# A change to a kernel

A Trainium2 kernel in raw Bass. Each change is traced through the code before it is run; then its result is given, and at the end why.

## The inputs

From the reference program:

~~~python
D_MODEL = 2048
BATCH = 1
SEQ = 1024
DEPTH = 1
DEC_BATCH = 1
DEC_SEQ = 64
PAST_LEN = 256
CHUNK = 64
E_POOL = 1024
N_POOL_GROUPS = 4
POOL_GROUP = E_POOL // N_POOL_GROUPS
POOL_WINDOWS = (2, 4, 8, 16)
POOL_BUF = max(POOL_WINDOWS) - 1
E_CONV = 1024
CONV_WIDTH = 3
CONV_BUF = CONV_WIDTH - 1
SPLIT_SIZES = (E_POOL, E_POOL, E_CONV, E_CONV, E_CONV, E_CONV, D_MODEL, D_MODEL)
IN_COLS = sum(SPLIT_SIZES)
SPLIT_IDX = tuple(int(i) for i in np.cumsum(SPLIT_SIZES)[:-1])
EPS = 1e-6
kernel_name = 'hybrid_pool_shortconv_gated_stream_step'
_drawn_inputs = setup_inputs
def setup_inputs(seed: int = 0) -> dict:
    key = jax.random.key(seed)
    ks = jax.random.split(key, 14)
    f32 = jnp.float32
    return {
        'x_prompt': jax.random.normal(ks[0], (BATCH, SEQ, D_MODEL), f32),
        'x_sample': jax.random.normal(ks[1], (DEC_BATCH, DEC_SEQ, D_MODEL), f32),
        'state_pool': jax.random.normal(ks[2], (DEPTH, DEC_BATCH, POOL_BUF, E_POOL), f32),
        'state_conv': jax.random.normal(ks[3], (DEPTH, DEC_BATCH, CONV_BUF, E_CONV), f32),
        'norm_g': 1.0 + 0.02 * jax.random.normal(ks[4], (DEPTH, D_MODEL), f32),
        'w_in': jax.random.normal(ks[5], (DEPTH, D_MODEL, IN_COLS), f32) * D_MODEL ** -0.5,
        'b_gate': 0.02 * jax.random.normal(ks[6], (DEPTH, 2 * D_MODEL), f32),
        'w_pool_mix': jax.random.normal(ks[7], (DEPTH, N_POOL_GROUPS, POOL_GROUP, POOL_GROUP), f32) * POOL_GROUP ** -0.5,
        'pool_scale': 1.0 + 0.02 * jax.random.normal(ks[8], (DEPTH, E_POOL), f32),
        'w_conv': jax.random.normal(ks[9], (DEPTH, CONV_WIDTH, E_CONV), f32) * CONV_WIDTH ** -0.5,
        'w_proj_pool': jax.random.normal(ks[10], (DEPTH, E_POOL, D_MODEL), f32) * E_POOL ** -0.5,
        'w_proj_conv': jax.random.normal(ks[11], (DEPTH, E_CONV, D_MODEL), f32) * E_CONV ** -0.5,
        'w_out': jax.random.normal(ks[12], (DEPTH, D_MODEL, D_MODEL), f32) * D_MODEL ** -0.5,
        'final_norm_g': 1.0 + 0.02 * jax.random.normal(ks[13], (D_MODEL,), f32),
    }
def setup_inputs(seed=0):
    import zlib
    import numpy as np
    out = dict(_drawn_inputs(seed))
    spreads = {}
    factors = {}
    for name, (base, spread) in spreads.items():
        noise = np.random.default_rng([zlib.crc32(name.encode()), seed]).standard_normal(out[name].shape)
        drawn = base * np.exp(spread * noise) if base else spread * noise
        out[name] = __import__('jax').numpy.asarray(drawn.astype(out[name].dtype))
    for name, factor in factors.items():
        out[name] = (out[name] * factor).astype(out[name].dtype)
    return out
~~~

## The kernel

This version passes the check below. Parts that the changes do not touch are left out, as marked.

~~~python
from contextlib import ExitStack
import concourse.bass as bass
from concourse import mybir
F32 = mybir.dt.float32
F32R = mybir.dt.float32r
ALU = mybir.AluOpType
ACT = mybir.ActivationFunctionType
P = 128
EPS = 1e-6
WINDOWS = (2, 4, 8, 16)
def bass_hybrid_stream_step(nc, x_prompt, x_sample, state_pool, state_conv, norm_g, w_in, b_gate,
                            w_pool_mix, pool_scale, w_conv, w_proj_pool, w_proj_conv, w_out,
                            final_norm_g, y_prompt, y_sample, new_pool_prompt, new_conv_prompt,
                            new_pool_sample, new_conv_sample):
    _, SEQ, D = x_prompt.shape
# ... lines 16 to 21 left out
    HALO = POOL_BUF + CONV_BUF
    TOK = SEQ + DEC
    TH = TOK // 2
    HC = TH // 2
# ... lines 26 to 28 left out
    KQ = 4
    NG = E // GROUP
    R = 4
    AH = SEQ // 2
# ... lines 33 to 36 left out
    NQ = 7
    TARGET = ((0, 0), (1, 1), (0, 1), (0, 1), (1, 1), (0, 0), (1, 0))
    XA, ZA, V, BG, CG, ZB, GA = (k * NG for k in range(7))
    GB = GA + 2 * NG
    ORDER, KIND = [], []
# ... lines 42 to 50 left out
    NOUT = D // (2 * P)
    H0, H1, YA, YB, M0, M1 = range(6)
# ... lines 53 to 59 stand in the diff
        return max(ph for ph in range(4) if FIRST[ph] <= g)
    def is_partial(g):
        return phase(g) == H1
    NC = 2
    SLOT0 = NC * NQ - 4 * NC
    CLASSIC = ((0, 0), (1, 0), (2, 1), (3, 1), (0, 2), (1, 2), (2, 3), (3, 3))
    COUPLED = [FIRST[ph + 1] - 2 for ph in (H0, H1, YA, YB)]
# ... lines 67 to 81 stand in the diff
        if s >= NC * NQ:
            return 8 * NC + s - NC * NQ + 1
        g, i = divmod(s - SLOT0, 4)
        return 8 * g + 4 + i + 1
    def split_of_slot(n):
        return n - SLOT0 + 1
    def sums_of(g, q):
# ... lines 89 to 95 stand in the diff
        del RAW_BEFORE[2 * a + 3]
# ... lines 97 to 102 stand in the diff
        RAW_TILE[m] = m if m < 3 else RAW_TILE[RAW_BEFORE[m]] if m in RAW_BEFORE else RAW_X
        RAW_COUNT[m] = 1 + sum(RAW_TILE[k] == RAW_TILE[m] for k in range(m))
    def operands_of(ph, o):
        return NQ * (ph - 1) + o + 1
    ACT_Q = (0, 1, 2, 6)
    act_count, dve_count = {}, {}
# ... lines 109 to 118 stand in the diff
        ph = phase(g)
        if ph in (H0, H1):
            return (g - (ph == H1)) % 3
        return (g - FIRST[ph] + 1) % 2
    def position(g):
        ph = phase(g)
# ... lines 125 to 127 left out
    stored_after, n_stored = {}, [0, 0, 0]
    for g in range(NP):
        ph, j = phase(g), position(g)
# ... lines 131 to 135 left out
        stored_after[g] = n_stored[ring(g)]
    with ExitStack() as ctx:
        def sem(name):
            return ctx.enter_context(nc.semaphore(name))
        def tile(name, shape, dt=F32):
            return ctx.enter_context(nc.sbuf_tensor(name, [P, *shape], dt))
        OPS_B = NQ * KQ * 2 * TH * 4
        PB_B = 2 * TOK * 4
        XE_N = POOL_BUF + SEQ + POOL_BUF + DEC
        U_N = CONV_BUF + SEQ + CONV_BUF + DEC
        XE_B = -(-2 * XE_N * 4 // 32) * 32
        DS_B = 2 * 2 * HC * 4
        XE0 = OPS_B
        PB0 = XE0 + XE_B
        WS0 = PB0 + 3 * PB_B
        DS0 = WS0 + XE_B
# ... lines 152 to 160 left out
        def at(name, offset, shape, dt=F32):
            n = 4
            for k in shape:
                n *= k
            assert offset + n <= ARENA, name
            return nc.alloc_sbuf_tensor_at(name, [P, *shape], dt, offset=base + offset)
        ops = at("ops", 0, [NQ, KQ, 2, TH], F32R)
# ... lines 168 to 180 left out
        ma = [at(f"ma{c}", DS0 + c * TOK * 4, [TOK]) for c in range(2)]
        so = at("so", DS0, [E])
# ... lines 183 to 188 stand in the diff
              for t, (place, t0) in enumerate(((0, 0), (0, 1), (5, 0), (5, 1), (6, 0), (3, 0), (3, 1), (1, 0), (1, 1)))]
        h1raw = at("h1raw", 2 * OP_B, [3, KQ, TOK])
        assert 2 * D * 4 <= OP_B == KQ * TOK * 4
# ... lines 192 to 202 left out
        hi = at("hi", HI0, [R, KQ * P], F32R)
        lo = at("lo", LO0, [R, KQ * P], F32R)
        sb = at("sb", SB0, [3, KQ * P])
# ... lines 206 to 243 left out
        gates = nc.dram_tensor("gates", (4 * NG, P, 2, TOK), F32, kind="Internal").ap()
        part_a = nc.dram_tensor("part_a", (NOUT, P, 2, TOK), F32, kind="Internal").ap()
# ... lines 246 to 251 stand in the diff
        def in_couple(g):
# ... lines 253 to 258 stand in the diff
            k = third if q in (1, 3) else other if q == 5 else chain
            if g < NC:
                k = (s - SLOT0) % 2
            return k
        def psum(s):
            return ps[bank(s)][:, :, 0:HC]
        def out_tile(g):
            return pb_first if g == 0 else pb_second if g == 1 else pb[ring(g)]
        def target(s):
            g, q = pair_of(s)
            c, th = TARGET[q]
            if g < NC:
# ... lines 271 to 276 stand in the diff
            yield 0, k * HC + POOL_BUF, n
            if n < HC:
# ... lines 279 to 281 left out
        def f32(a):
            return a.bitcast(F32)
# ... lines 284 to 300 left out
        first_hi = sem("first_hi")
# ... lines 302 to 307 stand in the diff
        w_lo = sem("w_lo")
        product_done = sem("product_done")
        act_drained = sem("act_drained")
        dve_drained = sem("dve_drained")
# ... lines 312 to 315 left out
        tb_made = sem("tb_made")
        tb_stored = sem("tb_stored")
        pb_landed = [sem(f"pb_landed{k}") for k in range(3)]
        pb_stored = [sem(f"pb_stored{k}") for k in range(3)]
# ... lines 320 to 385 left out
        def raw_pair(m):
            return raw_tile(m).rearrange("p (kt c) -> p kt c", c=2 * P)
        def raw_block(g, c, h):
# ... lines 389 to 399 stand in the diff
            return True, sums_of(g, q), sb_of(g, q)
        EARLY = -(-TH // P)
        TURNS = ((0, 0), (0, 1), (1, 0), (1, 1), (2, 0), (3, 0), (4, 0), (2, 1), (3, 1), (5, 0), (6, 0), (4, 1),
                 (7, 0), (8, 0), (5, 1), (6, 1), (7, 1), (8, 1))
        TURNED = {e: i + 1 for i, e in enumerate(TURNS)}
# ... lines 405 to 411 stand in the diff
            return y_prompt[0, t * P:(t + 1) * P, :] if t < SEQ // P else y_sample[0]
# ... lines 413 to 438 stand in the diff
            elif in_couple(g):
                both = a + 13, a + 15
# ... lines 441 to 450 stand in the diff
        REST_TILE = (3, 0, 3, 1)
# ... lines 452 to 462 left out
        REST_USE = (0, 6, 5, 7)
        USES = 8
# ... lines 465 to 521 left out
        FIRST_SUMS = ((T1, B12, B11), (T2, B22, T1), (T3, B22, B12), (T4, B21, T2))
        FIRST_OPS = ((0, B11), (5, B21), (6, B12), (3, B22), (1, T1), (2, T2), (4, T3), (6, T4))
        NF = len(FIRST_OPS)
# ... lines 525 to 529 left out
        stored_before = {}
# ... lines 531 to 539 left out
        def where(kind, i):
            return FIRST[H1] + [j for j in range(NIN) if KIND[j] == kind][i]
        def wait_product_drained(eng, s):
            if s in act_count:
                eng.wait_ge(act_drained, act_count[s])
            else:
                eng.wait_ge(dve_drained, dve_count[s])
        def wait_pair_stored(eng, g):
            eng.wait_ge(pb_stored[ring(g)], stored_after[g])
        def wait_x_split(eng, ph):
            eng.wait_ge(w_lo, split_of_slot(SLOT[COUPLED[ph] + 1, 6]))
# ... lines 551 to 562 left out
        def _(sp):
            def load_weights(m):
                if m >= 2 * NP:
                    return
# ... lines 567 to 573 stand in the diff
                        wait_x_split(sp, ph - 1)
                elif m >= 3:
                    before = RAW_BEFORE[m]
                    g, h = divmod(before, 2)
                    if g < NC:
# ... lines 579 to 584 stand in the diff
            def load_partial(g):
                j = position(g)
                before = g - 3
                kind, i = (KIND[j - 3], (j - 3 - CONV0) // 4) if j >= 3 else (None, 0)
                if j < 3:
                    sp.wait_ge(pb_stored[ring(g)], stored_after[g - 4])
                elif kind == "xa":
                    sp.wait_ge(dve_drained, dve_count[SLOT[before, 6]])
# ... lines 593 to 601 left out
            def load_operand(ph, o):
# ... lines 603 to 607 left out
                if o in waiting[ph]:
# ... lines 609 to 615 left out
                    dst = waiting[ph][o][:, :, :]
                else:
                    sp.wait_ge(product_done, done_of(SLOT[FIRST[ph] - 1, o]))
                    dst = ops_raw[o][:, :, 1, :]
                sp.dma_start(dst, opq[ph][:, SOURCE[o], :, :]).then_inc(ops_landed[o], 16)
            def load_blocks(kt):
                if kt == 0:
                    sp.wait_ge(h1_stored, 64)
                    sp.wait_ge(first_lo, NF)
                else:
                    sp.wait_ge(tb_made, 4 * kt)
                sp.dma_start(tb_in[:, :, :], opq[H1][:, 0:4, kt, :]).then_inc(tb_landed, 16)
# ... lines 628 to 692 left out
            for m in range(1, 2 * NC + 3):
                load_weights(m)
            for s in range(NC * NQ, NS):
# ... lines 696 to 703 stand in the diff
                if q == 0:
                    if ph == H1 and j < CONV0 and j % 4 == 1:
# ... lines 706 to 709 left out
                if r is not None and r >= 2:
                    i, c = NOUT - 1, {10: 0, 12: 1}.get(r, -1)
                if ph in (YA, YB) and 0 <= c < 2:
# ... lines 713 to 726 stand in the diff
                    load_t(0)
                if r == 6:
                    sp.wait_ge(product_done, done_of(SLOT[NP - 1, 1]))
                    load_out_weights(0, A00)
                if r == 8:
                    sp.wait_ge(product_done, done_of(SLOT[NP - 1, 2]))
                    load_out_weights(0, A10)
                if r == 10:
                    sp.wait_ge(product_done, done_of(SLOT[NP - 1, 3]))
                    load_t(1)
                if r == 12:
                    sp.wait_ge(product_done, done_of(SLOT[NP - 1, 4]))
# ... lines 739 to 799 left out
        def _(pool):
# ... lines 801 to 808 left out
            for i, w in enumerate(WINDOWS):
                for t in range(w - 1):
                    each = nc.gpsimd.memset(ratio[:, i, t:t + 1], w / (t + 1))
# ... lines 812 to 827 left out
            for i in (0, 2, 1, 3):
                kq, th = divmod(i, 2)
                wait_copied(pool, TURNED[EARLY - 1, 1] if th == 0 else len(TURNS))
                pool.dma_start(opq[H1][:, i, :, :], h1raw[:, 2 * kq, :, th * TH:(th + 1) * TH]).then_inc(h1_stored, 16)
            def store_sums(e):
                _, ph, kt = SUMS[e]
                pool.wait_ge(tb_made, 4 * e + 4)
                pool.dma_start(opq[ph][:, 4:8, kt, :], ts[ph][:, :, :]).then_inc(tb_stored, 16)
            def store_blocks(g, ph, kt):
                n = TH if ph < M0 else AH
                own = pb[ring(g)]
                pool.dma_start(opq[ph][:, 0, kt, :], own[:, 0, 0:n]).then_inc(pb_stored[ring(g)], 16)
                store_sums([(p, k) for _, p, k in SUMS].index((ph, kt)))
# ... lines 841 to 846 stand in the diff
                    wait_product_drained(pool, SLOT[g, q])
            def store_pair(g):
# ... lines 849 to 851 left out
                if ph == H0:
                    whole_pair(g)
                    pool.dma_start(part[j], out_tile(g)[:, :, :].rearrange("p c t -> p (c t)")).then_inc(pb_stored[k], 16)
                if ph == H1 and KIND[j] == "gate":
                    i = ORDER[j] - GA
                    pool.wait_ge(gate_made, 2 * [x for x in range(NIN) if KIND[x] == "gate"].index(j) + 2)
                    pool.dma_start(gates[i], pb[k][:, :, :]).then_inc(pb_stored[k], 16)
# ... lines 859 to 893 left out
            for s in range(NC * NQ, NS):
# ... lines 895 to 907 left out
                if q == 4 and ph == H1 and CONV0 < j <= GB0 and (j - CONV0) % 4 == 0:
# ... lines 909 to 914 stand in the diff
            store_low(0)
            store_last_pair(NP - 2)
# ... lines 917 to 932 left out
        def _(pe):
            def terms(b, w_slot, operand, weights, halves, fresh):
                for w, half in ((hi, 0), (hi, 1), (lo, 0)):
                    if w is lo:
                        pe.wait_ge(w_lo, weights)
                    elif half == 0:
                        pe.wait_ge(w_hi, weights)
                    if w is hi and halves is not None:
                        pe.wait_ge((halves[0], halves[1])[half], halves[2])
                    for kt in range(KQ):
                        for c in (0, 1):
                            mm = nc.tensor.matmul(ps[b][:, c, 0:HC], w[:, w_slot, kt * P:(kt + 1) * P],
                                                  operand[:, kt, half, c * HC:(c + 1) * HC],
                                                  start=fresh and kt == 0 and w is hi and half == 0,
                                                  stop=kt == KQ - 1 and w is lo, skip_group_check=not fresh)
                mm.then_inc(product_done, 1)
            def first_product(g, i):
# ... lines 950 to 956 left out
                if i in (0, 1) and g > 0:
                    wait_product_drained(pe, SLOT0 + 4 * g + i - 2)
# ... lines 959 to 967 stand in the diff
                        wait_product_drained(pe, NC * NQ - 2)
                    elif q == 1:
                        wait_copied(pe, len(TURNS))
                    else:
                        wait_product_drained(pe, NC * NQ - 1)
                elif q not in (0, 1, 5):
                    wait_product_drained(pe, SLOT[g, q - 2])
                elif q == 5 and in_couple(g):
                    wait_product_drained(pe, SLOT[g, 3])
                elif g - 1 in COUPLED:
                    if q == 0:
                        wait_product_drained(pe, SLOT[g - 2, 6])
                    elif ph == H1:
                        pe.wait_ge(ya_made, 4 * NG)
                    elif ph == YA:
                        pe.wait_ge(states_copied, 1)
                    elif ph == YB:
                        wait_product_drained(pe, SLOT[FIRST[YB] - 1, 5])
                elif after_couple:
                    wait_product_drained(pe, {0: SLOT[g - 2, 6], 1: SLOT[g - 2, 5], 5: SLOT[g - 1, 6]}[q])
                else:
                    wait_product_drained(pe, SLOT[g - 1, {0: 5, 1: 3, 5: 6}[q]])
                halves = None
                if g == NC:
                    halves = (first_hi, first_lo, (1, 5, 6, 4, 7, 2, 8)[q])
                elif ph > H0 and j == 0:
                    halves = (ops_hi, ops_lo, operands_of(ph, q))
                terms(bank(s), s % R, ops[:, q], split_of_slot(s), halves, q in (0, 1, 5))
# ... lines 996 to 1073 left out
            def mix(i, k):
# ... lines 1075 to 1080 left out
                for jb in range(2):
                    for kt in range(2):
                        for w, half in ((mix_hi, 0), (mix_hi, 1), (mix_lo, 0)):
                            mm = nc.tensor.matmul(ps[3][:, jb, 0:HC], w[:, kt, jb * P:(jb + 1) * P],
# ... lines 1085 to 1087 left out
            def turn_states():
# ... lines 1089 to 1091 left out
                for k in range(KE):
                    mm = nc.tensor.transpose(flat[3][0:2 * HALO, k * P:(k + 1) * P], tails[:, k, :], ident[:, :])
# ... lines 1094 to 1108 left out
            for s in range(NC * NQ, NS):
                g, q = AT_SLOT[s]
                ph, j = phase(g), g - FIRST[phase(g)]
                if ph == H1 and j < CONV0 and j % 4 == 3 and q >= 3:
# ... lines 1113 to 1119 stand in the diff
                else:
                    m_rest(p, q - NQ)
        @block.scalar
        def _(act):
            def split_hi(n):
# ... lines 1125 to 1127 left out
                if n >= SLOT0 + R:
                    act.wait_ge(product_done, done_of(n - R))
                if is_sum:
                    act.wait_ge(s_made, k)
# ... lines 1132 to 1140 stand in the diff
                        act.wait_ge(pb_stored[ring(g)], stored_before[g])
                    if g == NC:
                        act.wait_ge(first_lo, NF)
                if s == SLOT0:
                    act.wait_ge(row_squared, TT)
                if s == SLOT0 + 4:
                    act.wait_ge(t_made, 2)
                    act.wait_ge(first_lo, 5)
                if g < NC:
                    act.wait_ge(product_done, 8 * ((s - SLOT0) // 4) + (3, 4, 7, 8)[(s - SLOT0) % 4])
# ... lines 1151 to 1414 left out
            for s in range(NC * NQ, NS):
                g, q = AT_SLOT[s]
# ... lines 1417 to 1422 stand in the diff
                    input_sigmoid(INPUT_DONE[s], 1)
                if ph == H1:
                    input_post(j, q)
                if ph == YA and j == 1 and q == 2:
                    act.wait_ge(states_turned, 1)
                    nc.scalar.copy(so[0:2 * HALO, :], flat[3][0:2 * HALO, 0:E]).then_inc(states_copied, 1)
# ... lines 1429 to 1455 left out
        def _(dve):
            def split_lo(n):
                if n >= NS:
                    return
# ... lines 1460 to 1469 stand in the diff
                        dve.wait_ge(raw_landed[RAW_TILE[k]], 16 * RAW_COUNT[k])
                    a, b, op = raw_block(g, 1, 0), raw_block(g, 1, 1), ALU.add
                elif q == 2:
                    dve.wait_ge(s_made, sums_of(g, 1))
                    a, b, op = sb_of(g, 1), raw_block(g, 0, 0), ALU.subtract
                elif q == 3:
                    dve.wait_ge(s_made, sums_of(g, 2))
                    a, b, op = raw_block(g, 0, 1), sb_of(g, 2), ALU.subtract
# ... lines 1478 to 1486 stand in the diff
                    if q == 0 and is_kept(g - 1):
                        dve.wait_ge(act_drained, act_count[SLOT[g - 1, 6]])
                        dve.wait_ge(dve_drained, dve_count[SLOT[g - 1, 5]])
                    elif q == 0:
                        dve.wait_ge(pb_landed[ring(g)], landed_after[g])
                    if q in (3, 4, 5):
                        dve.wait_ge(dve_drained, dve_count[SLOT[g, (2, 1, 0)[q - 3]]])
                else:
                    dve.wait_ge(act_drained, act_count[SLOT[g, (2, 1, 0)[q - 3]]])
                dve.wait_ge(product_done, done_of(s))
                if phase(g) == H1 and KIND[g - FIRST[H1]] == "xa" and q >= 3:
                    b = bank(s)
                    src = pb[ring(g)]
                    for k, b0, n in ((0, 0, HC), (1, 0, HC)) if th == 0 else \
# ... lines 1501 to 1503 left out
                        each = nc.vector.tensor_tensor(xe[:, c, e0:e0 + n], ps[b][:, k, b0:b0 + n],
# ... lines 1505 to 1512 left out
            def first_operand_sum(k):
                dst, one, other = FIRST_SUMS[k]
# ... lines 1515 to 1936 left out
            for s in range(NC * NQ, NS):
                g, q = AT_SLOT[s]
                ph, j = phase(g), g - FIRST[phase(g)]
# ... lines 1940 to 1945 stand in the diff
                    block_sums(SUMS_AT[s], (0, 1))
                if s - 1 in SUMS_AT:
# ... lines 1948 to 1970 left out
def kernel(**inputs):
# ... lines 1972 to 1977 left out
    for name in _INS:
        a = _np.ascontiguousarray(inputs[name])
        arrays[f"in_{name}_dram"] = a
        args.append(nc.dram_tensor(f"in_{name}_dram", a.shape, _mybir.dt.from_np(a.dtype), kind="ExternalInput").ap())
# ... lines 1982 to 1986 left out
    for i, shape in enumerate(outs):
        args.append(nc.dram_tensor(f"out_{i}_dram", tuple(shape), _mybir.dt.float32, kind="ExternalOutput").ap())
# ... lines 1989 to 1991 left out
~~~

## The check

Each version is built for the chip and then run in the instruction-level simulator with its race detector on. The run must end, and the outputs must be finite and agree with the reference within bounds. A version can fail by a data race, a semaphore race, a deadlock, NaN or inf, wrong values, a read of memory that it has not written, or a refusal by the build. The simulator fills memory that was never written with NaN and refuses most reads of bytes that still belong to an earlier tile.

## Change 1, to the kernel above

~~~diff
--- before.py
+++ after.py
@@ -53,7 +53,6 @@
     SIZES = (NIN, NIN, NOUT, NOUT)
     FIRST = [sum(SIZES[:ph]) for ph in range(5)]
     NP = FIRST[4]
-    NS = NQ * NP
     CONV0 = 4 * NG
     GB0 = 8 * NG
     def phase(g):
@@ -67,15 +66,27 @@
     TURN = ((0, 0), (0, 1), (0, 2), (1, 0), (0, 3), (1, 1), (0, 4), (1, 2), (0, 5), (1, 3), (0, 6), (1, 4), (1, 5),
             (1, 6))
     assert all(a % 2 == 0 for a in COUPLED)
-    AT_SLOT = {}
+    QUAD0 = 10
+    QUADS = range(QUAD0, COUPLED[H0], 2)
+    L0, L1, L2, L3, L4, L5, L6 = range(NQ, 2 * NQ)
+    QUAD_TURN = ((0, 0), (0, L0), (0, 1), (0, L1), (0, 2), (0, L2), (0, 3), (0, L3), (0, 4), (0, L4), (0, L5), (1, 0),
+                 (0, L6), (1, 1), (1, 2), (1, 3), (1, 4))
+    assert (COUPLED[H0] - QUAD0) % 2 == 0
+    AT_SLOT, BASE = {}, {}
+    n_slots = NC * NQ
     for g in range(NC, NP):
-        for q in range(NQ):
-            if g in COUPLED:
-                for k in (q, NQ + q):
-                    AT_SLOT[NQ * g + k] = (g + TURN[k][0], TURN[k][1])
-            elif g - 1 not in COUPLED:
-                AT_SLOT[NQ * g + q] = (g, q)
+        if g - 1 in COUPLED or g - 1 in QUADS:
+            continue
+        BASE[g] = n_slots
+        for b, q in QUAD_TURN if g in QUADS else TURN if g in COUPLED else ((0, q) for q in range(NQ)):
+            AT_SLOT[n_slots] = (g + b, q)
+            n_slots += 1
+    NS = n_slots
     SLOT = {e: s for s, e in AT_SLOT.items()}
+    def in_quad(g):
+        return QUAD0 <= g < COUPLED[H0]
+    def first_of(g):
+        return g - (g - QUAD0) % 2
     def pair_of(s):
         return AT_SLOT[s] if s in AT_SLOT else divmod(s, NQ)
     def done_of(s):
@@ -89,7 +100,7 @@
         return SUM_COUNT[g, q]
     SUM_COUNT = {}
     for s in range(NC * NQ, NS):
-        if AT_SLOT[s][1] in (1, 2, 3, 4):
+        if AT_SLOT[s][1] % NQ in (1, 2, 3, 4):
             SUM_COUNT[AT_SLOT[s]] = len(SUM_COUNT) + 1
     RAW_BEFORE = {m: m - 3 for m in range(3, 2 * NP)}
     for a in COUPLED:
@@ -97,6 +108,12 @@
         RAW_BEFORE[2 * a + 4] = 2 * a
         RAW_BEFORE[2 * a + 5] = 2 * a + 2
         RAW_BEFORE[2 * a + 6] = 2 * a + 1
+    RAW_BEFORE[2 * QUAD0 + 3] = 2 * QUAD0 - 1
+    for a in QUADS:
+        RAW_BEFORE[2 * a + 2] = 2 * a
+        RAW_BEFORE[2 * a + 4] = 2 * a + 1
+        RAW_BEFORE[2 * a + 5] = 2 * a + 3
+        RAW_BEFORE[2 * a + (7 if a + 2 in QUADS else 6)] = 2 * a + 2
     RAW_X = 3
     RAW_TILE, RAW_COUNT = {}, {}
     for m in range(2 * NP):
@@ -109,10 +126,15 @@
     na = nd = 0
     for s in range(SLOT0, NS):
         g, q = pair_of(s)
-        if g >= NC and (is_partial(g) or q not in ACT_Q):
+        by_act = g < NC or not is_partial(g) and q in ACT_Q
+        by_dve = not by_act
+        if in_quad(g):
+            by_act = q in (0, 1, 2, L0, L1, L2, L6)
+            by_dve = q in (3, 4, L0, L2, L3, L4, L5, L6) or (g, q) == (first_of(g) + 1, 0)
+        if by_dve:
             nd += 1
             dve_count[s] = nd
-        else:
+        if by_act:
             na += 1
             act_count[s] = na
     def ring(g):
@@ -183,6 +205,9 @@
         tb_in = at("tb_in", XE0, [4, TH])
         ts = {ph: at(f"ts{ph}", WS0, [4, TH if ph < M0 else AH]) for ph in (H1, YA, YB, M0, M1)}
         waiting = {ph: {o: at(f"waiting{ph}_{o}", WS0, [KQ, TH]) for o in (0, 6)} for ph in (H1, YA, YB)}
+        T2_AT = ((DS0, DS0 + DS_B, WS0), (WS0 + DS_B, XE0, XE0 + DS_B))
+        t2 = [[at(f"t2_{c}{i}", o, [2, 2, HC], F32R) for i, o in enumerate(T2_AT[c])] for c in (0, 1)]
+        t2_raw = [[at(f"t2_raw{c}{i}", o, [2, 2, HC]) for i, o in enumerate(T2_AT[c])] for c in (0, 1)]
         raw_x = {ph: at(f"raw_x{ph}", XE0, [2 * KQ * P]) for ph in (H0, H1, YA, YB)}
         OP_B = KQ * 2 * TH * 4
         xn = [at(f"xn{t}", place * OP_B + t0 * D * 4, [D])
@@ -246,6 +271,8 @@
         opq = {ph: nc.dram_tensor(f"opq{ph}", (P, 8, KQ, TH if ph < M0 else AH), F32, kind="Internal").ap()
                for ph in (H1, YA, YB, M0, M1)}
         raw_b = nc.dram_tensor("raw_b", (P, KD, DEC), F32, kind="Internal").ap()
+        kept_b = nc.dram_tensor("kept_b", (2, P, 2, 2, HC), F32, kind="Internal").ap()
+        kept_t = nc.dram_tensor("kept_t", (2, P, 2, 2, HC), F32, kind="Internal").ap()
         low = nc.dram_tensor("low", (2, NQ, P, KQ, AH), F32, kind="Internal").ap()
         ps = [ctx.enter_context(nc.psum_tensor(f"ps{b}", [P, 2, 512], F32)) for b in range(4)]
         flat = [b[:, :, :].rearrange("p b n -> p (b n)") for b in ps]
@@ -253,6 +280,9 @@
             return g in COUPLED or g - 1 in COUPLED
         def bank(s):
             g, q = pair_of(s)
+            if in_quad(g):
+                x = (first_of(g) - QUAD0) // 2 % 2
+                return {0: x, 2: x, 4: x, 1: 2, 3: 2, L0: 3, L2: 3, L4: 3, L6: 3, L1: 1 - x, L3: 1 - x, L5: 1 - x}[q]
             chain, other, third = g % 2, 1 - g % 2, 2
             if in_couple(g):
                 other = third = 2 + g % 2
@@ -271,6 +301,18 @@
                 g, i = divmod(s - SLOT0, 4)
                 th, c = divmod(i, 2)
             return out_tile(g)[:, c, th * TH:(th + 1) * TH].rearrange("p (b n) -> p b n", n=HC)
+        def quad_target(s):
+            a, q = AT_SLOT[s]
+            b, half = TARGET[q - NQ]
+            return out_tile(a + b)[:, :, half * HC:(half + 1) * HC]
+        BANK_BEFORE, last_on = {}, {}
+        for s in range(NC * NQ, SLOT[COUPLED[H0] + 1, 6] + 1):
+            BANK_BEFORE[s] = last_on[bank(s)] if bank(s) in last_on else None
+            last_on[bank(s)] = s
+        def b01(c):
+            return ops[:, 5 + c, 0:2, :, HC:TH]
+        def b_block(c, j, k):
+            return ops[:, 5 + c, 2 * j:2 * j + 2, :, k * HC:(k + 1) * HC]
         V_B, V_S, V_W = 0, 2 * KD, 2 * KD + KE
         def quarter(k):
             n = min(HC, SEQ - k * HC)
@@ -302,6 +344,12 @@
         first_lo = sem("first_lo")
         h1_stored = sem("h1_stored")
         t_made = sem("t_made")
+        t2_made = [sem(f"t2_made{c}") for c in range(2)]
+        t2_hi = [sem(f"t2_hi{c}") for c in range(2)]
+        t2_kept = sem("t2_kept")
+        b01_kept = sem("b01_kept")
+        t4_landed = sem("t4_landed")
+        b01_landed = sem("b01_landed")
         raw_landed = [sem(f"raw_landed{k}") for k in range(4)]
         s_made = sem("s_made")
         w_hi = sem("w_hi")
@@ -389,11 +437,20 @@
             return raw_pair(2 * g + h)[:, :, c * P:(c + 1) * P]
         def sb_of(g, q):
             return sb[:, (sums_of(g, q) - 1) % 3, :].rearrange("p (kt c) -> p kt c", c=P)
+        def quad_block(a, b, j):
+            return raw_pair(2 * (a + b) + 1)[:, 2 * j:2 * j + 2, :]
+        def quad_sum(a, q):
+            return sb[:, (sums_of(a, q) - 1) % 3, :].rearrange("p (kt c) -> p kt c", c=2 * P)
         def prep_source(n):
             g, q = pair_of(n)
             if g < NC:
                 m, c = divmod(n - SLOT0, 2)
                 return False, m, raw_block(m // 2, c, m % 2)
+            if q in (L0, L5, L6):
+                b, j = {L0: (0, 0), L5: (0, 1), L6: (1, 1)}[q]
+                return False, 2 * (g + b) + 1, quad_block(g, b, j)
+            if q >= NQ:
+                return True, sums_of(g, q), quad_sum(g, q)
             if q in (0, 5, 6):
                 c, h = {0: (0, 0), 5: (0, 1), 6: (1, 1)}[q]
                 return False, 2 * g + h, raw_block(g, c, h)
@@ -405,7 +462,7 @@
         SCALED_ACT = (2, 4, 6, 8)
         COPIED_ACT = ((5, 1), (7, 1))
         def split_of(t, n):
-            return t[:, n % R, :].rearrange("p (kt c) -> p kt c", c=P)
+            return t[:, n % R, :].rearrange("p (kt c) -> p kt c", c=2 * P if n in AT_SLOT and AT_SLOT[n][1] >= NQ else P)
         def x_rows(t):
             return x_prompt[0, t * P:(t + 1) * P, :] if t < SEQ // P else x_sample[0]
         def y_rows(t):
@@ -413,26 +470,26 @@
         def rows(t):
             return P if t < SEQ // P else DEC
         block = ctx.enter_context(nc.Block())
-        SUMS = [(NQ * (FIRST[H0] + 4 + k) + 3, H1, k) for k in range(KQ)]
-        SUMS += [(NQ * (FIRST[H1] + 4 * (k + 1)), YA, k) for k in range(KQ)]
-        SUMS += [(NQ * (FIRST[H1] + CONV0 + 4 * (k + 1)) + 4, YB, k) for k in range(KQ)]
-        SUMS += [(NQ * (FIRST[YB] + k + 1) + 1, (M0, M1)[k // KQ], k % KQ) for k in range(NOUT - 2)]
+        SUMS = [(BASE[FIRST[H0] + 3 + k] + 3, H1, k) for k in range(KQ)]
+        SUMS += [(BASE[FIRST[H1] + 4 * (k + 1)], YA, k) for k in range(KQ)]
+        SUMS += [(BASE[FIRST[H1] + CONV0 + 4 * (k + 1)] + 4, YB, k) for k in range(KQ)]
+        SUMS += [(BASE[FIRST[YB] + k + 1] + 1, (M0, M1)[k // KQ], k % KQ) for k in range(NOUT - 2)]
         SUMS += [(NS + k, M1, kt) for k, kt in enumerate((KQ - 2, KQ - 1))]
         SUMS_AT = {s: e for e, (s, _, _) in enumerate(SUMS)}
         SUMMED = {ph: sum(p <= ph for _, p, _ in SUMS) for ph in range(6)}
         SOURCE = (0, 4, 5, 3, 6, 2, 7)
         ROUNDS = (4, 9, 11, 13, 15, 16, 17)
-        ROUNDED = {NQ * COUPLED[ph - 1] + r: (ph, o) for ph in (H1, YA, YB) for o, r in enumerate(ROUNDS)}
+        ROUNDED = {BASE[COUPLED[ph - 1]] + r: (ph, o) for ph in (H1, YA, YB) for o, r in enumerate(ROUNDS)}
         SPLIT = {s + 1: e for s, e in ROUNDED.items()}
         LOADED = {}
         for ph in (H1, YA, YB):
             b = COUPLED[ph - 1] + 1
             for o in range(NQ):
-                s = NQ * (b - 1) + {0: 1, 6: 7}[o] if o in waiting[ph] else SLOT[b, o] + 1
+                s = BASE[b - 1] + {0: 1, 6: 7}[o] if o in waiting[ph] else SLOT[b, o] + 1
                 LOADED.setdefault(s, []).append((ph, o))
         MERGED_AT = {}
         for g in range(FIRST[YA], NP - 1):
-            a = NQ * (g - g % 2)
+            a = BASE[g - g % 2] if in_couple(g) else None
             both = SLOT[g, 6], SLOT[g, 6] + 1
             if g in COUPLED:
                 both = a + 9, a + 11
@@ -441,10 +498,27 @@
             for c in range(2):
                 MERGED_AT[both[c]] = (g, c)
         INPUT_DONE = {SLOT[g, 6] + 1: g - FIRST[H1] for g in range(FIRST[H1], FIRST[YA])}
-        STORED_AT = {SLOT[g, 6] + 1: g for g in range(NC, NP - 2)}
-        del STORED_AT[NQ * FIRST[YB]]
-        STORED_AT[NQ * FIRST[YB] + 2] = FIRST[YB] - 1
-        LAST = NQ * (NP - 2)
+        STORED_AT = {SLOT[g, 6] + 1: g for g in range(NC, NP - 2) if not in_quad(g)}
+        for a in QUADS:
+            STORED_AT[SLOT[a, L5] + 2] = a
+            STORED_AT[SLOT[a + 1, 4] + 1] = a + 1
+        del STORED_AT[BASE[FIRST[YB]]]
+        STORED_AT[BASE[FIRST[YB]] + 2] = FIRST[YB] - 1
+        QUAD_LOADS = {BASE[QUAD0 - 1] + 4: (2 * QUAD0 + 3,)}
+        for a in QUADS:
+            last = a + 2 not in QUADS
+            for k, m in ((1, 2 * a + 2), (6, 2 * a + 4), (9, 2 * a + 5), (11, 2 * a + (6 if last else 7))):
+                QUAD_LOADS[BASE[a] + k] = (m,)
+            if last:
+                QUAD_LOADS[BASE[a] + 13] = (2 * a + 7,)
+        T2_STEPS = 12
+        t2_at = BASE[QUAD0 - 3] + 2
+        T2_OFF = ((-7, -6, -5, -4, -3, 0, 1, 2, 4, 5, 5, 6), (3, 6, 7, 8, 9, 10, 11, 12, 14, 15, 15, 16))
+        T2_AT_SLOT = {}
+        for c in (0, 1):
+            for k, o in enumerate(T2_OFF[c]):
+                T2_AT_SLOT.setdefault(t2_at + o, []).append((c, k))
+        LAST = BASE[NP - 2]
         PARTS = ((0, 0), (0, 1), (1, 1), (1, 0))
         NM = len(PARTS)
         REST_AFTER = {(0, 3): 0, (4, 3): 2, (5, 3): 1, (6, 0): 3}
@@ -567,7 +641,7 @@
                 if RAW_TILE[m] == RAW_X:
                     ph = phase(m // 2)
                     if ph == H0:
-                        sp.wait_ge(tb_made, 4 * KQ)
+                        sp.wait_ge(product_done, done_of(SLOT[QUADS[-1], L6]))
                     if ph == H1:
                         sp.wait_ge(yb_made, 2 * NG)
                     if ph in (YA, YB):
@@ -579,6 +653,12 @@
                         sp.wait_ge(w_lo, 4 * g + 2 * h + 2)
                     elif h == 0:
                         sp.wait_ge(s_made, sums_of(g, 4))
+                    elif in_quad(g):
+                        if g in QUADS:
+                            sp.wait_ge(w_lo, split_of_slot(SLOT[g, L5]))
+                        else:
+                            sp.wait_ge(w_lo, split_of_slot(SLOT[g - 1, L6]))
+                            sp.wait_ge(s_made, sums_of(g, 3))
                     else:
                         sp.wait_ge(w_lo, split_of_slot(SLOT[g, 6]))
                 sp.dma_start(raw_pair(m), weights_of(m // 2, m % 2)).then_inc(raw_landed[RAW_TILE[m]], 16)
@@ -696,8 +776,21 @@
                 g, q = AT_SLOT[s]
                 ph, j = phase(g), g - FIRST[phase(g)]
                 a = g - g % 2
-                r = s - NQ * a if in_couple(g) else None
-                if q == 0 and r is None:
+                r = s - BASE[a] if in_couple(g) else None
+                if s in QUAD_LOADS:
+                    for m in QUAD_LOADS[s]:
+                        load_weights(m)
+                if s == BASE[QUAD0]:
+                    sp.wait_ge(product_done, done_of(SLOT[QUAD0 - 1, 6]))
+                    sp.wait_ge(b01_kept, 32)
+                    sp.wait_ge(t2_kept, 32)
+                    for c in (0, 1):
+                        sp.dma_start(f32(b01(c)), kept_t[c]).then_inc(t4_landed, 16)
+                if s == SLOT[QUADS[-1], L6] + 1:
+                    sp.wait_ge(product_done, done_of(SLOT[QUADS[-1], L6]))
+                    for c in (0, 1):
+                        sp.dma_start(f32(b01(c)), kept_b[c]).then_inc(b01_landed, 16)
+                if q == 0 and r is None and not in_quad(g):
                     load_weights(2 * g + 3)
                 if r in (3, 8, 9):
                     load_weights(2 * a + {3: 4, 8: 5, 9: 6}[r])
@@ -713,14 +806,14 @@
                     load_gate((ph - YA) * NOUT + i, c)
                     if ph == YB:
                         load_first_branch(i, c)
-                if q == 4 and r is None:
+                if q == 4 and r is None and not in_quad(g) and g + 1 != QUAD0:
                     load_weights(2 * g + 4)
                     if g + 1 in COUPLED:
                         load_weights(2 * g + 5)
                 for e in LOADED.get(s, ()):
                     load_operand(*e)
-                if ph == H0 and 4 <= g < 4 + KQ and q == 0:
-                    load_blocks(g - 4)
+                if ph == H0 and 3 <= g < 3 + KQ and q == 0:
+                    load_blocks(g - 3)
                 r = s - LAST
                 if r == 4:
                     sp.wait_ge(product_done, done_of(SLOT[NP - 1, 0]))
@@ -841,6 +934,10 @@
                 pool.dma_start(opq[ph][:, 2:4, kt, :], own[:, 1, 0:2 * n].rearrange("p (b n) -> p b n", n=n)) \
                     .then_inc(pb_stored[ring(g)], 16)
             def whole_pair(g):
+                if in_quad(g):
+                    for e in ((g, L2), (g, L5)) if g in QUADS else ((g, 2), (g, 4)):
+                        wait_product_drained(pool, SLOT[e])
+                    return
                 if g < NC:
                     wait_product_drained(pool, SLOT0 + 4 * g + 3)
                 for q in range(3, NQ) if g >= NC else ():
@@ -909,6 +1006,14 @@
                     store_pair(g - 1)
                 if s - 2 in SUMS_AT and ph == H0:
                     store_sums(SUMS_AT[s - 2])
+                if s == BASE[QUAD0 - 4]:
+                    pool.wait_ge(first_lo, NF)
+                    for c in (0, 1):
+                        pool.dma_start(kept_b[c], f32(b01(c))).then_inc(b01_kept, 16)
+                for c in (0, 1):
+                    if (c, 7) in T2_AT_SLOT.get(s, ()):
+                        pool.wait_ge(t2_made[c], 8)
+                        pool.dma_start(kept_t[c], f32(t2[c][2][:, :, :, :])).then_inc(t2_kept, 16)
             pool.wait_ge(product_done, done_of(NS - 1))
             wait_x_split(pool, YB)
             nc.gpsimd.memset(rest[DEC:2 * DEC, :], 0.0).then_inc(rest_set, 1)
@@ -959,9 +1064,42 @@
                 place, _ = FIRST_OPS[f]
                 terms(i % 2, (SLOT0 + 4 * g + n) % R, ops[:, place], 4 * g + n + 1, (first_hi, first_lo, f + 1),
                       i in (0, 1, 4, 5))
+            def quad_product(s):
+                a, q = AT_SLOT[s]
+                i = q - NQ
+                if BANK_BEFORE[s] is not None:
+                    wait_product_drained(pe, BANK_BEFORE[s])
+                if (a, q) == (QUAD0, L1):
+                    for c in (0, 1):
+                        pe.wait_ge(t2_made[c], T2_STEPS)
+                if (a, q) == (QUAD0, L6):
+                    pe.wait_ge(t4_landed, 32)
+                b = bank(s)
+                for w, half in ((hi, 0), (hi, 1), (lo, 0)):
+                    if w is lo:
+                        pe.wait_ge(w_lo, split_of_slot(s))
+                    elif half == 0:
+                        pe.wait_ge(w_hi, split_of_slot(s))
+                    for kt in range(2):
+                        for c in (0, 1):
+                            k = 2 * kt + c
+                            operand = (b_block(c, 0, 0), t2[c][0], t2[c][1], b_block(c, 1, 1), t2[c][2],
+                                       b_block(c, 1, 0), b01(c))[i]
+                            mm = nc.tensor.matmul(ps[b][:, c, 0:HC], w[:, s % R, k * P:(k + 1) * P],
+                                                  operand[:, kt, half, :],
+                                                  start=i in (0, 1, 5) and kt == 0 and w is hi and half == 0,
+                                                  stop=kt == 1 and w is lo, skip_group_check=i not in (0, 1, 5))
+                mm.then_inc(product_done, 1)
             def product(s):
                 g, q = AT_SLOT[s]
                 ph, j = phase(g), g - FIRST[phase(g)]
+                if ph == H0 and g > NC:
+                    if BANK_BEFORE[s] is not None:
+                        wait_product_drained(pe, BANK_BEFORE[s])
+                    if (g, q) == (COUPLED[H0], 5):
+                        pe.wait_ge(b01_landed, 32)
+                    terms(bank(s), s % R, ops[:, q], split_of_slot(s), None, q in (0, 1, 5))
+                    return
                 after_couple = g - 2 in COUPLED
                 if g == NC and q in (0, 1, 5):
                     if q == 0:
@@ -1113,7 +1251,10 @@
                     mix(j // 4, q - 3)
                 if ph == YA and j == 1 and q == 0:
                     turn_states()
-                product(s)
+                if q >= NQ:
+                    quad_product(s)
+                else:
+                    product(s)
             for p, q, t in EVENTS:
                 if q < NQ:
                     m_product(p, q, t)
@@ -1132,9 +1273,32 @@
                 else:
                     act.wait_ge(raw_landed[RAW_TILE[k]], 16 * RAW_COUNT[k])
                 nc.scalar.activation(split_of(hi, n), src, ACT.Copy).then_inc(w_hi, 1)
+            def quad_drain(s):
+                g, q = AT_SLOT[s]
+                a = first_of(g)
+                if (g, q) in ((a, 0), (a, L1)):
+                    own = a if q == 0 else a + 1
+                    act.wait_ge(pb_stored[ring(own)], stored_before[own])
+                act.wait_ge(product_done, done_of(s))
+                if q == L1:
+                    dst, src = quad_target(s), psum(s)
+                elif q >= NQ:
+                    dst, src = quad_target(s)[:, 1, :], psum(s)[:, 1, :]
+                elif (g, q) == (a + 1, 0):
+                    dst, src = target(s)[:, 0, :], psum(s)[:, 0, :]
+                else:
+                    dst, src = target(s), psum(s)
+                nc.scalar.copy(dst, src).then_inc(act_drained, 1)
+            def t2_round(c, k):
+                for i in (2,) if k == 7 else (0, 1, 2):
+                    act.wait_ge(t2_made[c], 7 if k == 7 else 9)
+                    nc.scalar.copy(t2[c][i][:, :, 0, :], t2_raw[c][i][:, :, 1, :]).then_inc(t2_hi[c], 1)
             def drain(s):
                 g, q = pair_of(s)
                 if s not in act_count:
+                    return
+                if in_quad(g):
+                    quad_drain(s)
                     return
                 if q == 0 and g >= NC:
                     if stored_before[g] > 0:
@@ -1417,6 +1581,9 @@
                 ph, j = phase(g), g - FIRST[phase(g)]
                 drain(s - 1)
                 split_hi(s + R - 1)
+                for c, k in T2_AT_SLOT.get(s, ()):
+                    if k in (7, 9):
+                        t2_round(c, k)
                 if ph == H1 and q == 6:
                     input_sigmoid(j, 0)
                 if s in INPUT_DONE:
@@ -1460,10 +1627,26 @@
                 _, _, src = prep_source(n)
                 dve.wait_ge(w_hi, split_of_slot(n))
                 nc.vector.tensor_tensor(split_of(lo, n), src, f32(split_of(hi, n)), ALU.subtract).then_inc(w_lo, 1)
+            def quad_weight_sum(a, q):
+                if q == L1:
+                    dve.wait_ge(raw_landed[RAW_TILE[2 * a + 3]], 16 * RAW_COUNT[2 * a + 3])
+                    one, other, op = quad_block(a, 1, 0), quad_block(a, 1, 1), ALU.add
+                elif q == L2:
+                    dve.wait_ge(s_made, sums_of(a, L1))
+                    one, other, op = quad_sum(a, L1), quad_block(a, 0, 0), ALU.subtract
+                elif q == L3:
+                    dve.wait_ge(s_made, sums_of(a, L2))
+                    one, other, op = quad_block(a, 0, 1), quad_sum(a, L2), ALU.subtract
+                else:
+                    one, other, op = quad_block(a, 0, 0), quad_block(a, 1, 0), ALU.subtract
+                nc.vector.tensor_tensor(quad_sum(a, q), one, other, op).then_inc(s_made, 1)
             def weight_sum(n):
-                if n >= NS or AT_SLOT[n][1] not in (1, 2, 3, 4):
+                if n >= NS or AT_SLOT[n] not in SUM_COUNT:
                     return
                 g, q = AT_SLOT[n]
+                if q >= NQ:
+                    quad_weight_sum(g, q)
+                    return
                 m = 2 * g
                 if q == 1:
                     for k in (m, m + 1):
@@ -1478,9 +1661,77 @@
                 else:
                     a, b, op = raw_block(g, 0, 0), raw_block(g, 1, 0), ALU.subtract
                 nc.vector.tensor_tensor(sb_of(g, q), a, b, op).then_inc(s_made, 1)
+            def quad_drain(s):
+                g, q = AT_SLOT[s]
+                a = first_of(g)
+                b = a + 1
+                after_act = {(a, 3): (a, 2), (a, 4): (a, L2), (a, L0): (a, 0), (a, L2): (a, 0), (a, L3): (a, L2),
+                             (a, L4): (a, L1), (a, L5): (a, L0), (b, 0): (a, L1), (a, L6): (b, 0), (b, 3): (b, 2),
+                             (b, 4): (b, 2)}[g, q]
+                after_dve = {(a, 4): (a, L3), (a, L3): (a, L2), (a, L5): (a, 4), (b, 0): (a, L4), (b, 4): (a, L4)}
+                dve.wait_ge(act_drained, act_count[SLOT[after_act]])
+                if (g, q) in after_dve:
+                    dve.wait_ge(dve_drained, dve_count[SLOT[after_dve[g, q]]])
+                dve.wait_ge(product_done, done_of(s))
+                if q in (L0, L2, L6):
+                    own, src = quad_target(s)[:, 0, :], psum(s)[:, 0, :]
+                elif q >= NQ:
+                    own, src = quad_target(s), psum(s)
+                elif (g, q) == (b, 0):
+                    own, src = target(s)[:, 1, :], psum(s)[:, 1, :]
+                else:
+                    own, src = target(s), psum(s)
+                each = nc.vector.tensor_tensor(own, own, src, ALU.add)
+                if q == 4:
+                    own = out_tile(g)[:, 1, 0:TH].rearrange("p (b n) -> p b n", n=HC)
+                    each = nc.vector.tensor_tensor(own, own, psum(s), ALU.add)
+                each.then_inc(dve_drained, 1)
+            def t2_step(c, k):
+                p1, p2, p3 = t2_raw[c]
+                spare_a, spare_b = p1[:, :, 0, :], p2[:, :, 0, :]
+                t1, t_2, t3 = p1[:, :, 1, :], p2[:, :, 1, :], p3[:, :, 1, :]
+                def whole(block):
+                    return f32(block[:, :, 0, :]), f32(block[:, :, 1, :])
+                if (c, k) == (0, 0):
+                    dve.wait_ge(first_lo, NF)
+                    dve.wait_ge(pb_stored[ring(0)], stored_after[0])
+                if (c, k) in ((0, 5), (1, 0)):
+                    dve.wait_ge(tb_stored, 16 * SUMMED[H1])
+                if k in (2, 4, 6, 7, 8):
+                    dve.wait_ge(t2_made[c], k)
+                if k == 7:
+                    dve.wait_ge(t2_hi[c], 1)
+                if k == 8:
+                    dve.wait_ge(t2_kept, 16 * c + 16)
+                if k >= 9:
+                    dve.wait_ge(t2_hi[c], k - 7)
+                if k == 0:
+                    dst, (one, other), op = spare_a, whole(b01(c)), ALU.add
+                if k == 1:
+                    dst, (one, other), op = t1, whole(b_block(c, 0, 0)), ALU.add
+                if k == 2:
+                    dst, one, other, op = t1, spare_a, t1, ALU.subtract
+                if k == 3:
+                    dst, (one, other), op = spare_b, whole(b_block(c, 1, 1)), ALU.add
+                if k == 4:
+                    dst, one, other, op = t_2, spare_b, t1, ALU.subtract
+                if k == 5:
+                    dst, (one, other), op = t3, whole(b_block(c, 1, 0)), ALU.add
+                if k == 6:
+                    dst, one, other, op = t3, t3, t_2, ALU.subtract
+                if k == 8:
+                    dst, one, other, op = t3, spare_b, spare_a, ALU.subtract
+                if k == 7 or k >= 9:
+                    i = 2 if k == 7 else k - 9
+                    dst, one, other, op = t2[c][i][:, :, 1, :], t2_raw[c][i][:, :, 1, :], f32(t2[c][i][:, :, 0, :]), \
+                        ALU.subtract
+                nc.vector.tensor_tensor(dst, one, other, op).then_inc(t2_made[c], 1)
             def drain(s):
                 g, q = pair_of(s)
                 if s not in dve_count:
+                    return
+                if in_quad(g):
+                    quad_drain(s)
                     return
                 c, th = TARGET[q]
                 if is_partial(g):
@@ -1940,6 +2191,8 @@
                 drain(s - 1)
                 split_lo(s + R - 1)
                 weight_sum(s + R)
+                for e in T2_AT_SLOT.get(s, ()):
+                    t2_step(*e)
                 if ph == H1:
                     input_post(j, q)
                 if s in SUMS_AT:
~~~

### Trace

1. Hunks in diff order.
- NS becomes a counted total. QUADS, L0..L6, QUAD_TURN and BASE are new, and AT_SLOT is filled in another way.
- SUM_COUNT takes q % 7. RAW_BEFORE gets quad chains.
- act_count and dve_count may now both hold one slot.
- t2 tiles go at DS0, WS0 and XE0. DRAM tensors kept_b and kept_t are new.
- bank() gets a quad table. quad_target, BANK_BEFORE, b01 and b_block are new.
- Semaphores t2_made, t2_hi, t2_kept, b01_kept, t4_landed and b01_landed are new. prep_source and split_of gain quad forms.
- SUMS, ROUNDED, LOADED, MERGED_AT and STORED_AT are rebased, and QUAD_LOADS is new.
- SP gets quad loads and b01 swaps. Pool gets a new whole_pair and kept stores.
- PE gets quad_product and a BANK_BEFORE path in product.
- ACT gets quad_drain and t2_round. DVE gets quad_weight_sum, quad_drain and t2_step.

2. Numbers: TOK=1088, TH=544, HC=272, NIN=40, NOUT=8, NP=96, FIRST=(0,40,80,88,96), COUPLED=(38,78,86,94). QUADS is 10,12,...,36, and 28 is even, so the assert holds. BASE[2]=14 and BASE[10]=70. QUAD_TURN has 17 entries: (a,0)+0, L0+1, (a,1)+2, L1+3, (a,2)+4, L2+5, (a,3)+6, L3+7, (a,4)+8, L4+9, L5+10, (b,0)+11, L6+12, (b,1)+13 up to (b,4)+16. The BASE keys used by SUMS (3..6, 44..56, 60..72, 89..94) all exist.

3. Does the algebra hold? Products 5 and 6 of both pairs use the odd raw tiles with ops[5] and ops[6], and both targets are th=0. The operand list is B11, T1, T2, B22, T3, B21, T4. t2_step makes T1=B12-B11 (k=2), T2=B22-T1 (k=4), T4=B21-T2 (k=6) and T3=B22-B12 (k=8), which matches FIRST_SUMS. ACT copies for L0 and L2 on c=1 create the c=1, th=0 region of tile a. The additional add at q=4 supplies the chain that product 6 used to carry. For tile b, L1 copies half 1, so (b,0) copies half 0 and adds half 1. The values are right.

4. t2 memory: one tile is 2*2*272*4=4352 B = DS_B. ts and tb_in are 8704 B each, and `dve.wait_ge(tb_stored, 16 * SUMMED[H1])` (64) precedes k=5 of c=0 and k=0 of c=1. The DS0 pair is guarded by `pb_stored[ring(0)]`; the line placing pb_first is left out. The waiting tiles at WS0 are loaded by SP from BASE[38]+1, after SP waited for `done_of(SLOT[QUADS[-1], L6])`, so all t2 reads have ended.

5. Can t2_kept >= 16 for c=0 be met by c=1's DMA? Pool issues c=1's after t2_made[1] >= 8, and DVE reaches that step (offset 12) after c=0's k=8 (offset 4), which itself waits. The two are ordered.

6. t2_hi: the k=7 round gives 1, the k=9 round gives 2, 3, 4, and DVE waits k-7 = 2, 3, 4. ACT overwrites the spares only after t2_made 9, hence after k=8 read them.

7. b01: kept_b is stored early, T4 overwrites it after b01_kept 32, t2_kept 32 and the end of (9,6), and L6 waits t4_landed 32. The restore waits for the last L6, and (38,5) waits b01_landed 32. Nothing else in the quads reads B01.

8. Sums in sb: with counts k..k+7 for 1, L1, 2, L2, 3, L3, 4, L4, L2 (k+3) overwrites the slot of 1 (k), already read by 2. Sum 3 (k+4) overwrites L1's slot after L2 read it. L3 overwrites 2's slot after 3 read it. This is sound.

9. Raw tiles, a=10: 22 after 20, 24 after 21, 25 after 23, 27 after 22. SP at +1 needs the sum (10,4), made by DVE at +4. At +9, m=25 needs L6's split (DVE at +9) and sum (b,3) (DVE at +11). Tile 25 is first needed by DVE at +16. No cycle appears.

10. Banks, x=0: (a,0), (a,2), (a,4), then (b,0), (b,2), (b,4) use bank 0. (a,1), (a,3) and their b forms use bank 2. L0, L2, L4, L6 use bank 3. L1, L3, L5 use bank 1. Each chain starts at 0, 1 or 5 and no foreign chain cuts in.

11. Does each reuse of a bank wait for every reader? quad_product(L2) executes `wait_product_drained(pe, BANK_BEFORE[s])` with BANK_BEFORE = slot of L0. L0 has two readers: ACT copies `psum(s)[:, 1, :]`, and DVE adds `psum(s)[:, 0, :]`. Both counts exist, since L0 is in by_act and by_dve. The unchanged helper reads `if s in act_count: eng.wait_ge(act_drained, ...)` and `else: eng.wait_ge(dve_drained, ...)`. For L0 only the ACT half is awaited.

12. Could another chain cover DVE's read? DVE does at s: drain(s-1), split_lo(s+3), weight_sum(s+4). Drain of L0 (+1) is at s=+2. L2's weights (+5) need s_made from DVE at s=+1, then ACT's split_hi at s=+2. Both can precede the DVE drain. The `w_lo` wait for L2 stands only before the lo terms, while 16 hi matmuls (2 halves, 2 kt and c 0/1 give 8 instructions; 16 overstates it) already write bank 3.

13. Correction to step 12: the hi terms are 8 matmuls, and four of them write c=0. Products before L2 add nothing: (a,1) waits for the previous user of bank 2, L1 for that of bank 1, and (a,2) for ACT's drain of (a,0). (a,2)'s w_lo (+4) comes from DVE at s=+1, again before the drain of L0. No wait reaches DVE's drain of L0.

14. The same hole recurs. L4 (+9) waits only for ACT's part of L2, whose DVE part is at s=+6, while sum L4 and w_lo (+8) are from DVE s=+5. (b,2) (+14) waits only for ACT's part of (b,0), with DVE's part at s=+12 while w_lo (+13) and sum (+14) come from s=+10. L6 to the next L0 (+18) is covered by later w_lo waits.

15. The Trainium skill's PSUM page says PSUM must be guarded by bank and quadrant with semaphores, because the chip does not arbitrate a TensorE write against a VectorE read. Here the write also goes to the same c=0 bytes DVE reads.

16. Pool's whole_pair: L2 (ACT) and L5 (DVE) for a, (b,2) and (b,4) for b, cover all earlier drains on both in-order queues, so it is fine there.

17. Ranking: arithmetic, space reuse and load order hold on the printed lines. The first fault expected is in quad 10, where PE's L2 write to ps[3] is unordered with DVE's read for L0. On common timings three products lie between, so values would probably be right. A detector of missing order should report it as a data race.

Verdict before the run: it fails with a data race (chance of passing: 12 in 100).

### Result

The version failed with a data race.

~~~text
PsumBankConflict: PSUM bank conflict (core 0): PE WRITE(ps3) and the earlier DVE READ(ps3) both use PSUM bank 6, partitions 0-31, and nothing orders them: the earlier instruction is DVE instruction #206 and engine PE is only synchronized with DVE instructions through #205.
Prior Instruction I-25831 : DVE TensorTensor wait:S[product_done]>=74 out=[dt.float32@pb1_58_set:[[2176, 128], [1, 272]]] in=[dt.float32@pb1_58_set:[[2176, 128], [1, 272]], dt.float32@ps3_set:[[1024, 128], [1, 272]]] op=AluOpType.add  update:S[dve_drained]++1
Current Instruction I-3811 :  PE Matmult wait:S[w_hi]>=70 out=[dt.float32@ps3_set:[[1024, 128], [1, 272]]] in=[dt.float32r@t2_01_88_set:[[1088, 128], [1, 272]], dt.float32r@hi_123_set+1536:[[2048, 128], [1, 128]]] start_tensor_calc=False stop_tensor_calc=False tile_size=(128, 128) tile_position=(0, 0) 
~~~

## Trying a fix

Steps 11 to 14 found this. DVE's `product_done` >= 74 belongs to slot 71, (10, L0); PE's `w_hi` >= 70 belongs to slot 75, (10, L2). DVE's read is #206, PE is synchronized only through #205. The helper must await both counts, which also closes L4 and (b,2).

~~~diff
--- before.py
+++ after.py
@@ -617,5 +617,5 @@
             if s in act_count:
                 eng.wait_ge(act_drained, act_count[s])
-            else:
+            if s in dve_count:
                 eng.wait_ge(dve_drained, dve_count[s])
         def wait_pair_stored(eng, g):
~~~

Slots with one reader keep their single wait; split slots now make PE wait for both readers before reusing the bank. DVE's drains of L0, L2 and (b,0), at offsets 2, 6 and 12, need only products up to offset 10 besides their own, so no cycle shows against PE's products at 5, 9 and 14. What remains is a second fault behind the first, in left-out numbering or in later reuse of the t2 bytes; the printed lines show none. Chance of passing: 77 in 100.

The patched version passed the check.

The pass confirms the missing wait and that the added waits close no cycle. `if s in dve_count:` makes PE wait for both readers, which cures the fault; the patched version was not run on a chip. The helper serves L0, L2, L6 and (b,0), so no other place needs mending. It gives up only PE's freedom to refill a bank before DVE's drain; the split between ACT and DVE stays. Where L6 is awaited, w_lo waits already gave that order.

## Why change 1 failed

The Trainium skill's PSUM page gives the rule: a TensorE write and a VectorE read of one bank and quadrant need a semaphore between them. Before the change every slot stood in one count only, so the helper's if/else reached its sole reader. A chip would be exposed too: the page reports a collision error and wrong read data when the two overlap. Whether they overlap here was not run.

The trace in hindsight. Step 11 decided it, and steps 12 and 13 showed that no other wait closes the gap. Step 12's "16 hi matmuls" is false; 8 is right, as step 13 corrects. Step 9's "first needed by DVE at +16" is false: `split_lo(s + R - 1)` for the next L0 (+18) and `weight_sum(s + R)` for the slot at +19 both run at +15. The two further sites of step 14, L4 after L2 and (b,2) after (b,0), follow from the code; the patched version awaits both counts there. Its pass also supports the conclusions of steps 3 to 10 in the simulator, though not that figure in step 9. Step 4 rested on the left-out placing of `pb_first`, and step 17's "values would probably be right" was not run.

To carry over. When a change lets two engines drain one PSUM slot, check each helper that waits for that slot's drain: an if/else over the counts waits for one reader only. Then check whether any other wait reaches the second reader before the bank is rewritten.
